# A change to a kernel

A Trainium2 kernel in Tile for eight cores. Each change is traced through the code before it is run; then its result is given, and at the end why.

## The inputs

From the reference program:

~~~python
D_MODEL = 2048
BATCH = 1
SEQ = 256
DEPTH = 1
ATTN_WIDTH = D_MODEL // 2
CONV_WIDTH = D_MODEL - ATTN_WIDTH
D_MIX = ATTN_WIDTH + CONV_WIDTH
DIFF_HEAD_DIM = 64
N_DIFF_HEADS = ATTN_WIDTH // (2 * DIFF_HEAD_DIM)
CONV_KERNEL = 31
Q_BLOCK = 128
PEER_HEADS = 8
PEER_KEYS = 128
N_EXPERTS = PEER_KEYS * PEER_KEYS
PEER_TOPK = 16
PEER_KEY_DIM = 256
PEER_TOK_BLOCK = 64
EPS = 1e-6
IN_COLS = 3 * ATTN_WIDTH + 2 * CONV_WIDTH
kernel_name = "hybrid_diffattn_conformer_peer_block"
_drawn_inputs = setup_float32
def setup_float32(seed: int = 0) -> dict:
    key = jax.random.key(0)
    ks = jax.random.split(key, 24)
    D = D_MODEL
    f32 = jnp.float32
    nrm = lambda k, shape, s: jax.random.normal(k, shape, f32) * s
    gain = lambda k, shape: 1.0 + nrm(k, shape, 0.05)
    return {
        "x": nrm(ks[0], (BATCH, SEQ, D), 1.0),
        "c": nrm(ks[1], (BATCH, D), 1.0),
        "w_ada": nrm(ks[2], (DEPTH, D, 6 * D), 0.2 * D ** -0.5),
        "b_ada": nrm(ks[3], (DEPTH, 6 * D), 0.01),
        "g_pre_mix": gain(ks[4], (DEPTH, D)),
        "g_post_mix": gain(ks[5], (DEPTH, D)),
        "g_pre_ffn": gain(ks[6], (DEPTH, D)),
        "g_post_ffn": gain(ks[7], (DEPTH, D)),
        "w_in": nrm(ks[8], (DEPTH, D, IN_COLS), D ** -0.5),
        "lambda_q1": nrm(ks[9], (DEPTH, DIFF_HEAD_DIM), 0.1),
        "lambda_k1": nrm(ks[10], (DEPTH, DIFF_HEAD_DIM), 0.1),
        "lambda_q2": nrm(ks[11], (DEPTH, DIFF_HEAD_DIM), 0.1),
        "lambda_k2": nrm(ks[12], (DEPTH, DIFF_HEAD_DIM), 0.1),
        "g_subln": gain(ks[13], (DEPTH, 2 * DIFF_HEAD_DIM)),
        "conv_w": nrm(ks[14], (DEPTH, CONV_KERNEL, CONV_WIDTH), CONV_KERNEL ** -0.5),
        "conv_b": nrm(ks[15], (DEPTH, CONV_WIDTH), 0.01),
        "conv_ln_g": gain(ks[16], (DEPTH, CONV_WIDTH)),
        "conv_ln_b": nrm(ks[17], (DEPTH, CONV_WIDTH), 0.01),
        "w_out": nrm(ks[18], (DEPTH, D_MIX, D), D_MIX ** -0.5),
        "peer_wq": nrm(ks[19], (DEPTH, D, PEER_HEADS * PEER_KEY_DIM), D ** -0.5),
        "peer_k1": nrm(ks[20], (DEPTH, PEER_KEYS, PEER_KEY_DIM // 2), (PEER_KEY_DIM // 2) ** -0.5),
        "peer_k2": nrm(ks[21], (DEPTH, PEER_KEYS, PEER_KEY_DIM // 2), (PEER_KEY_DIM // 2) ** -0.5),
        "peer_u": nrm(ks[22], (DEPTH, N_EXPERTS, D), D ** -0.5),
        "peer_v": nrm(ks[23], (DEPTH, N_EXPERTS, D), (PEER_HEADS * PEER_TOPK) ** -0.5),
    }
def setup_float32(seed=0):
    import zlib
    import numpy as np
    out = dict(_drawn_inputs(seed))
    spreads = {}
    factors = {'g_pre_mix': 3.672,
     'g_post_mix': 4.355,
     'g_post_ffn': 8.0,
     'lambda_q1': 8.0,
     'lambda_k1': 8.0,
     'lambda_k2': 31.777,
     'g_subln': 5.113,
     'conv_b': 8.0,
     'conv_ln_g': 5.733,
     'conv_ln_b': 8.0,
     'lambda_q2': 2.778}
    for name, (base, spread) in spreads.items():
        noise = np.random.default_rng([zlib.crc32(name.encode()), seed]).standard_normal(out[name].shape)
        drawn = base * np.exp(spread * noise) if base else spread * noise
        out[name] = __import__('jax').numpy.asarray(drawn.astype(out[name].dtype))
    for name, factor in factors.items():
        out[name] = (out[name] * factor).astype(out[name].dtype)
    return out
def setup_inputs():
    return {k: jnp.asarray(v).astype(jnp.bfloat16) for k, v in setup_float32(0).items()}
~~~

## The kernel

This version passes the check below.

~~~python
import contextlib
import numpy as np
from concourse import bass, mybir
F32 = mybir.dt.float32
BF = mybir.dt.bfloat16
U32 = mybir.dt.uint32
ACT = mybir.ActivationFunctionType
ALU = mybir.AluOpType
AX = mybir.AxisListType
GROUPS = [list(range(8))]
EPS = 1e-6
LAMBDA_INIT = 0.8 - 0.6 * 1.0
NT = 20
U_MID = 9
V_EARLY = 8
CORES = ("core_a", "core_b", "hbm")
TT = range(2)
def input_shard_spec():
    last2 = (None, CORES)
    return {
        "w_ada": (None, CORES, None),
        "c": last2,
        "g_post_mix": last2,
        "g_pre_ffn": last2,
        "g_post_ffn": last2,
        "conv_w": (None, None, CORES),
        "conv_b": last2,
        "conv_ln_g": last2,
        "conv_ln_b": last2,
        "w_out": (None, None, CORES),
        "peer_wq": (None, None, CORES),
        "peer_u": (None, CORES, None),
        "peer_v": (None, CORES, None),
    }
class Exchange:
    def __init__(self, tc, outs):
        self.ctx = tc.collective(replica_groups=GROUPS, shared_outs=outs, sems=len(outs))
        self.cc = self.ctx.__enter__()
        self.n = 0
    def send(self, out, in_, pattern, form="repeat"):
        sem = self.cc.sems[self.n]
        self.n += 1
        inc = self.cc.remote_dma_broadcast_einops(out, in_, remote_sem=sem, **{form: pattern})
        self.cc.wait_inc(sem, inc, acquire=[out])
    def close(self):
        self.ctx.__exit__(None, None, None)
def kernel(tc, ins, outs):
    nc = tc.nc
    v, s, g, pe, sp = nc.vector, nc.scalar, nc.gpsimd, nc.tensor, nc.sync
    dep = mybir.DependencyInfo(mybir.DependencyClass.Sync, mybir.DependencyReason.DATA)
    bulk = []
    def pace(ins_, depth=2, after=None):
        if len(bulk) >= depth:
            tc.add_manual_dep(ins_.ins, bulk[-depth].ins.name, dep, reason="pace")
        if after is not None:
            tc.add_manual_dep(ins_.ins, after.ins.name, dep, reason="keep the queue clear for an exchange")
        bulk.append(ins_)
    def bulk_load(out, in_, depth=2, after=None):
        pace(sp.dma_start(out=out, in_=in_), depth, after)
    with contextlib.ExitStack() as st:
        K = st.enter_context(tc.sbuf_pool(name="keep", bufs=1))
        W = st.enter_context(tc.sbuf_pool(name="work", bufs=1))
        PS = st.enter_context(tc.psum_pool(name="ps", bufs=2))
        st.enter_context(tc.manual_schedule())
        def u4(shape, dt, name):
            return K.tile(list(shape), dt, name=name, tag="u4", bufs=16)
        def v4(shape, dt, name):
            return K.tile(list(shape), dt, name=name, tag="v4", bufs=9)
        def o4(shape, dt, name):
            return K.tile(list(shape), dt, name=name, tag="o4", bufs=4)
        def w1(name, shape=(128, 256), dt=F32):
            return W.tile(list(shape), dt, name=name, tag="w1", bufs=10)
        def w2(name, shape=(128, 2, 256), dt=F32):
            return W.tile(list(shape), dt, name=name, tag="w2", bufs=5)
        def small(name, n=2, dt=F32):
            return K.tile([128, n], dt, name=name)
        def psum(tag, shape=(128, 512), dt=F32):
            return PS.tile(list(shape), dt, name=tag, bufs={"tr": 2, "mm": 4, "gg": 2}[tag])
        ident_f = K.tile([128, 128], F32, name="ident_f")
        g.memset(ident_f[:], 0.0)
        g.affine_select(out=ident_f[:], in_=ident_f[:], pattern=[[-1, 128]], compare_op=ALU.not_equal,
                        fill=1.0, base=0, channel_multiplier=1)
        m1g = K.tile([128, 8, 32], F32, name="m1g")
        ex = Exchange(tc, [m1g[:]])
        rowsC = K.tile([2, 128], BF, name="rowsC")
        s.dma_start(out=rowsC[:], in_=ins["c"].rearrange("o (r q) -> (o r) q", q=128))
        rowsA = K.tile([128, 128], BF, name="rowsA")
        rowsB = K.tile([128, 128], BF, name="rowsB")
        v.memset(rowsA[:], 0.0)
        v.memset(rowsB[:], 0.0)
        r128 = lambda ap: ap.rearrange("o (r q) -> (o r) q", q=128)
        ada_v = ins["w_ada"][0].rearrange("(k p) n -> p k n", p=128)
        def ada_load(i, start):
            pair = []
            for k in range(2):
                a = v4([128, 2048], BF, "ada")
                start(out=a[:], in_=ada_v[:, k, 2048 * i : 2048 * (i + 1)])
                pair.append(a)
            return pair
        adaA = [ada_load(i, sp.dma_start) for i in range(2)]
        s.dma_start(out=rowsA[0:32, :], in_=r128(ins["b_ada"][:, 0:4096]))
        s.dma_start(out=rowsA[32:48, :], in_=r128(ins["g_pre_mix"][:, :]))
        x_nat = [u4([128, 2048], BF, "x_nat") for _ in TT]
        for tt in TT:
            sp.dma_start(out=x_nat[tt][:], in_=ins["x"][0, 128 * tt : 128 * tt + 128, :])
        pid = sp.partition_id()
        gpid = g.partition_id()
        g.dma_start(out=rowsB[0:31, :], in_=ins["conv_w"][0])
        g.dma_start(out=rowsB[31:32, :], in_=ins["conv_b"][:, :])
        g.dma_start(out=rowsB[32:33, :], in_=ins["conv_ln_g"][:, :])
        g.dma_start(out=rowsB[33:34, :], in_=ins["conv_ln_b"][:, :])
        g.dma_start(out=rowsB[34:35, :], in_=ins["g_subln"][:, :])
        g.dma_start(out=rowsB[35:37, :], in_=r128(ins["g_post_mix"][:, :]))
        g.dma_start(out=rowsB[37:39, :], in_=r128(ins["g_pre_ffn"][:, :]))
        ident_b = K.tile([128, 128], BF, name="ident_b")
        v.tensor_copy(ident_b[:], ident_f[:])
        ones_f = K.tile([128, 128], F32, name="ones_f")
        v.memset(ones_f[:], 1.0)
        brow = K.tile([1, 4], F32, name="brow")
        v.memset(brow[:], 0.0)
        upad = W.tile([128, 286], F32, name="upad")
        v.memset(upad[:, 0:30], 0.0)
        uhl = W.tile([128, 2, 288], BF, name="uhl")
        v.memset(uhl[:, :, 0:30], 0.0)
        def rsqrt(out, in_, scale, tmp):
            v.tensor_scalar(tmp, in_, scale, EPS, ALU.mult, ALU.add)
            s.activation(tmp, tmp, ACT.Sqrt)
            v.reciprocal(out, tmp)
        def rsqrt_newton(out, in_, scale, tmp):
            yield v.tensor_scalar(in_, in_, scale, EPS, ALU.mult, ALU.add)
            yield v.tensor_scalar(out.bitcast(U32), in_.bitcast(U32), 1, None, ALU.logical_shift_right)
            yield v.tensor_scalar(out.bitcast(U32), out.bitcast(U32), -1.0, float(0x5F3759DF), ALU.mult, ALU.add)
            for _ in range(3):
                yield v.tensor_tensor(tmp, out, out, ALU.mult)
                yield v.scalar_tensor_tensor(tmp, tmp, -0.5, in_, ALU.mult, ALU.mult)
                yield v.scalar_tensor_tensor(out, tmp, 1.5, out, ALU.add, ALU.mult)
        def bcast(cols, ps):
            for i, c_ in enumerate(cols):
                pe.matmul(ps[:, 128 * i : 128 * i + 128], c_.to_broadcast([128, 128]), ident_f[:], start=True, stop=True)
            return ps
        tp = psum("tr", (128, 2), BF)
        pe.transpose(tp[:], rowsC[:], ident_b[0:2, 0:2])
        cT = small("cT")
        v.tensor_copy(cT[:], tp[:])
        sig = small("sig")
        s.activation(sig[:], cT[:], ACT.Tanh, scale=0.5)
        v.tensor_scalar(sig[:], sig[:], 0.5, 0.5, ALU.mult, ALU.add)
        cs = small("cs")
        v.tensor_tensor(cs[:], sig[:], cT[:], ALU.mult)
        chl = K.tile([128, 2, 2], BF, name="chl")
        v.tensor_copy(chl[:, :, 0], cs[:])
        v.tensor_tensor(chl[:, :, 1], cs[:], chl[:, :, 0], ALU.subtract)
        def ada_mm(ps, cb0, a):
            for cb in range(16):
                for k in range(2):
                    pe.matmul(ps[:, cb0 + cb, :], a[k][:, 128 * cb : 128 * cb + 128], chl[:, k, :],
                              start=(k == 0), stop=(k == 1))
        mp1 = psum("mm", (128, 32, 2))
        ada_mm(mp1, 0, adaA[0])
        tp = psum("tr", (128, 128), BF)
        pe.transpose(tp[:], rowsA[:], ident_b[:])
        vecA = K.tile([128, 64], F32, name="vecA")
        v.tensor_copy(vecA[:], tp[:, 0:64])
        ada_mm(mp1, 16, adaA[1])
        m1p = small("m1p", 32)
        m1r = v.tensor_reduce(m1p[:], mp1[:], AX.X, ALU.add)
        ex.send(m1g[:], m1p[:], "R p f -> S p R f")
        ex.close()
        win = {}
        win_v = ins["w_in"][0].rearrange("(k p) n -> p k n", p=128)
        for j in (4, 3, 0, 1, 2):
            win[j] = v4([128, 16, 128], BF, "win")
            for k in range(0, 16, 8):
                bulk_load(win[j][:, k : k + 8], win_v[:, k : k + 8, bass.ds(pid * 128 + 1024 * j, 128)], after=m1r if bulk else None)
        g.dma_start(out=rowsB[39:41, :], in_=r128(ins["g_post_ffn"][:, :]))
        g.dma_start(
            out=rowsB[41:49, :],
            in_=ins["b_ada"][0, 4096:12288].rearrange("(q n) -> q n", q=4)[:, bass.ds(gpid * 256, 256)]
            .rearrange("q (r n) -> q r n", n=128),
        )
        lamv = K.tile([1, 4, 64], BF, name="lamv")
        for i, n in enumerate(("lambda_q1", "lambda_k1", "lambda_q2", "lambda_k2")):
            g.dma_start(out=lamv[:, i, :], in_=ins[n][:, :])
        tab = nc.inline_tensor(
            np.array([[2.0 ** -(i + 1), 16.0 * i] for i in range(8)], np.float32), name="core_tab"
        )
        g.dma_start(out=brow[:, 1:3], in_=tab[bass.ds(gpid, 1), :])
        ssx = small("ssx")
        for tt in TT:
            junk = K.tile([128, 2048], BF, name="junk", tag="h2")
            s.activation(junk[:], x_nat[tt][:], ACT.Square, accum_out=ssx[:, tt : tt + 1])
        xT = [u4([128, 8, 256], BF, "xT") for _ in range(2)]
        def x_transpose(q, copy):
            tp = psum("tr", (128, 4, 256), BF)
            for i in range(4):
                for tt in TT:
                    pe.transpose(tp[:, i, 128 * tt : 128 * tt + 128],
                                 x_nat[tt][:, 128 * (4 * q + i) : 128 * (4 * q + i + 1)], ident_b[:])
            copy(xT[q // 2][:, 4 * (q % 2) : 4 * (q % 2) + 4, :], tp[:])
        x_transpose(0, v.tensor_copy)
        mod1 = small("mod1", 32)
        v.tensor_reduce(mod1[:], m1g[:].rearrange("p r f -> p f r"), AX.X, ALU.add)
        v.tensor_tensor(mod1[:], mod1[:], vecA[:, 0:32], ALU.add)
        gs = small("gs", 16)
        v.scalar_tensor_tensor(gs[:], mod1[:, 16:32], 1.0, vecA[:, 32:48], ALU.add, ALU.mult)
        x_transpose(1, v.tensor_copy)
        hh = K.tile([128, 16, 2, 258], BF, name="hh", tag="b16")
        v.tensor_copy(hh[:, :, 0, 256], mod1[:, 0:16])
        v.tensor_tensor(hh[:, :, 0, 257], mod1[:, 0:16], hh[:, :, 0, 256], ALU.subtract)
        x_transpose(2, s.copy)
        x_transpose(3, v.tensor_copy)
        xd = lambda d: xT[d // 8][:, d % 8, :]
        rx, rtmp = small("rx"), small("rtmp")
        ssq = small("ssq")
        v.tensor_copy(ssq[:], ssx[:])
        newton = rsqrt_newton(rx[:], ssq[:], 1.0 / 2048, rtmp[:])
        for d in range(16):
            next(newton, None)
            if d % 4 == 3:
                g.tensor_scalar(hh[:, d, 0, 0:256], xd(d), gs[:, d : d + 1], None, ALU.mult)
            else:
                s.activation(hh[:, d, 0, 0:256], xd(d), ACT.Copy, scale=gs[:, d : d + 1])
            v.scalar_tensor_tensor(hh[:, d, 1, 0:256], xd(d), gs[:, d : d + 1], hh[:, d, 0, 0:256], ALU.mult, ALU.subtract)
        rel = K.tile([128, 384], F32, name="rel")
        ks = [slice(0, 128), slice(128, 384)]
        for tt in TT:
            n = 128 * (tt + 1)
            g.iota(rel[:, ks[tt]], pattern=[[1, n]], base=-128 * tt, channel_multiplier=-1,
                   allow_small_or_imprecise_dtypes=True)
            g.affine_select(out=rel[:, ks[tt]], in_=rel[:, ks[tt]], pattern=[[-1, n]], compare_op=ALU.is_ge,
                            fill=-1e30, base=128 * tt, channel_multiplier=1)
        iota16 = small("iota16", 16)
        g.iota(iota16[:], pattern=[[1, 16]], base=0, channel_multiplier=0, allow_small_or_imprecise_dtypes=True)
        iota128 = o4([128, 128, 16], BF, "iota128")
        g.iota(iota128[:], pattern=[[1, 128], [0, 16]], base=0, channel_multiplier=0,
               allow_small_or_imprecise_dtypes=True)
        tokrel = small("tokrel", 16)
        g.iota(tokrel[:], pattern=[[1, 16]], base=0, channel_multiplier=-1, allow_small_or_imprecise_dtypes=True)
        x_own = K.tile([128, 2, 256], BF, name="x_own")
        sp.dma_start(
            out=x_own[:],
            in_=ins["x"][0].rearrange("(a p) d -> p a d", p=128)[:, :, bass.ds(pid * 256, 256)],
        )
        k12 = K.tile([128, 2, 128], BF, name="k12")
        sp.dma_start(out=k12[:, 0, :], in_=ins["peer_k1"][0])
        sp.dma_start(out=k12[:, 1, :], in_=ins["peer_k2"][0])
        UT, V = {}, {}
        uv, vvw = ins["peer_u"][0], ins["peer_v"][0]
        def u_load(b):
            UT[b] = u4([128, 16, 128], BF, "ut")
            pace(sp.dma_start_transpose(out=UT[b][:], in_=uv[128 * b : 128 * b + 128, :]))
        def v_load(b, **kw):
            V[b] = (u4 if (5 <= b < 11 or b == 15) else v4)([128, 2048], BF, "V")
            bulk_load(V[b][:], vvw[128 * b : 128 * b + 128, :], **kw)
        def w256(name):
            out = []
            for i in range(2):
                w_ = v4([128, 8, 256], BF, name)
                bulk_load(w_[:], ins[name][0, 1024 * i : 1024 * i + 1024, :].rearrange("(k p) n -> p k n", p=128))
                out.append(w_)
            return out
        wout = w256("w_out")
        ada2 = [ada_load(2, bulk_load)]
        def proj_t(j, ps=None, ds=range(16)):
            ps = ps or psum("mm", (128, 258))
            for d in ds:
                pe.matmul(ps[:], win[j][:, d, :], hh[:, d, 0, :], start=(d == 0), stop=False, skip_group_check=True)
                pe.matmul(ps[:, 0:256], win[j][:, d, :], hh[:, d, 1, 0:256], start=False, stop=(d == 15), skip_group_check=True)
            return ps
        def evac(ps, name):
            b_ = W.tile([128, 1], F32, name="pb", bufs=5)
            v.tensor_reduce(b_[:], ps[:, 256:258], AX.X, ALU.add)
            t_ = w1(name)
            v.tensor_tensor(t_[:], ps[:, 0:256], rb[:], ALU.mult)
            return t_, b_
        gate_ps = proj_t(4)
        rbp = bcast([rx[:, 0:1], rx[:, 1:2]], psum("gg", (128, 256)))
        rb = K.tile([128, 256], F32, name="rb")
        s.copy(rb[:], rbp[:])
        tp = psum("tr", (128, 128), BF)
        pe.transpose(tp[:], rowsB[:], ident_b[:])
        vec = K.tile([128, 64], F32, name="vec")
        s.copy(vec[:], tp[:, 0:64])
        gt_, gb_ = evac(gate_ps, "gt_")
        gbh = small("gbh", 1)
        v.tensor_scalar(gbh[:], gb_[:], 0.5, None, ALU.mult)
        s.activation(gt_[:], gt_[:], ACT.Tanh, scale=0.5, bias=gbh[:])
        dg = u4([128, 16, 128], BF, "dg"), u4([128, 16, 128], BF, "dg")
        for j in range(NT):
            if j % 2:
                s.activation(dg[j // 16][:, j % 16, :], ident_b[:], ACT.Copy, scale=vec[:, j : j + 1])
            else:
                v.tensor_scalar(dg[j // 16][:, j % 16, :], ident_b[:], vec[:, j : j + 1], None, ALU.mult)
        v.tensor_scalar(gt_[:], gt_[:], 0.5, 0.5, ALU.mult, ALU.add)
        a_ps = proj_t(3)
        lp = K.tile([1, 2, 64], F32, name="lp")
        v.tensor_tensor(lp[:], lamv[:, 0:4:2, :], lamv[:, 1:4:2, :], ALU.mult)
        ls = K.tile([1, 2], F32, name="ls")
        v.tensor_reduce(ls[:], lp[:], AX.X, ALU.add)
        s.activation(ls[:], ls[:], ACT.Exp)
        v.tensor_scalar(brow[:, 0:1], ls[:, 0:1], ls[:, 1:2], LAMBDA_INIT, ALU.subtract, ALU.add)
        ps = psum("tr", (128, 4))
        pe.matmul(ps[:], ones_f[0:1, :], brow[:], start=True, stop=True)
        core = small("core", 4)
        v.tensor_copy(core[:], ps[:])
        neg_lam = small("neg_lam", 1)
        v.tensor_scalar(neg_lam[:], core[:, 0:1], -1.0, None, ALU.mult)
        gsub = small("gsub", 1)
        v.tensor_scalar(gsub[:], vec[:, 34:35], 1.0 - LAMBDA_INIT, None, ALU.mult)
        v.tensor_scalar(rel[:], rel[:], core[:, 1:2], None, ALU.mult)
        at_, ab_ = evac(a_ps, "at_")
        v.scalar_tensor_tensor(upad[:, 30:286], at_[:], ab_[:], gt_[:], ALU.add, ALU.mult)
        v.tensor_copy(uhl[:, 0, 30:286], upad[:, 30:286])
        v.tensor_tensor(uhl[:, 1, 30:286], upad[:, 30:286], uhl[:, 0, 30:286], ALU.subtract)
        q_ps = proj_t(0)
        cps = psum("gg", (128, 256))
        for j in range(NT):
            for hl in range(2):
                pe.matmul(cps[:], dg[j // 16][:, j % 16, :], uhl[:, hl, j : j + 256], start=(j + hl == 0), stop=(j + hl == NT))
        acc = [[w1("acc"), w1("acc")] for _ in range(2)]
        last = [None, None]
        for n, j in enumerate(range(NT, 31)):
            c_ = n % 2
            if n < 2:
                v.tensor_scalar(acc[c_][0][:], upad[:, j : j + 256], vec[:, j : j + 1], vec[:, 31:32] if n == 0 else None,
                                ALU.mult, ALU.add if n == 0 else ALU.bypass)
                last[c_] = acc[c_][0]
            else:
                nxt = acc[c_][(n // 2) % 2]
                v.scalar_tensor_tensor(nxt[:], upad[:, j : j + 256], vec[:, j : j + 1], last[c_][:], ALU.mult, ALU.add)
                last[c_] = nxt
        v.tensor_tensor(last[0][:], last[0][:], last[1][:], ALU.add)
        qt_, qb_ = evac(q_ps, "qt_")
        qT = qt_
        s.activation(qT[:], qt_[:], ACT.Identity, bias=qb_[:])
        k_ps = proj_t(1, ds=range(7))
        yc = w2("yc")
        v.tensor_tensor(yc[:, 0, :], cps[:], last[0][:], ALU.add)
        s.activation(yc[:, 1, :], yc[:, 0, :], ACT.Square)
        ps = psum("gg", (128, 4))
        for tt in TT:
            for i in range(2):
                pe.matmul(ps[:, 2 * tt + i : 2 * tt + i + 1], yc[:, i, 128 * tt : 128 * tt + 128], ones_f[:, 0:1], start=True, stop=True)
        cst = small("cst", 4)
        v.tensor_copy(cst[:], ps[:])
        proj_t(1, k_ps, range(7, 16))
        csg = K.tile([128, 8, 4], F32, name="csg")
        yg = {}
        for src in (1, 0):
            for hl in range(2):
                yg[src, hl] = u4([128, 8, 256], BF, "yg")
        m2g = K.tile([128, 8, 6], F32, name="m2g")
        xsg = K.tile([128, 8, 6], F32, name="xsg")
        h2 = K.tile([128, 2, 8, 2, 256], BF, name="h2", tag="h2")
        ex = Exchange(tc, [csg[:], yg[1, 0][:], yg[1, 1][:], m2g[:], yg[0, 0][:], yg[0, 1][:], xsg[:], h2[:, 0], h2[:, 1]])
        ex.send(csg[:], cst[:], "R p f -> S p R f")
        kt_, kb_ = evac(k_ps, "kt_")
        kT = kt_
        s.activation(kT[:], kt_[:], ACT.Identity, bias=kb_[:])
        sps = [psum("gg", (128, 384)), psum("mm", (128, 384))]
        v_ps = proj_t(2, ds=range(5))
        for m in range(2):
            for tt in TT:
                pe.matmul(sps[m][:, ks[tt]], qT[64 * m : 64 * m + 64, 128 * tt : 128 * tt + 128],
                          kT[64 * m : 64 * m + 64, 0 : 128 * (tt + 1)], start=True, stop=True)
        proj_t(2, v_ps, range(5, 16))
        ct = K.tile([128, 2, 2], F32, name="ct")
        cr = v.tensor_reduce(ct[:].rearrange("p a b -> p (a b)"), csg[:].rearrange("p r f -> p f r"), AX.X, ALU.add)
        mean = small("mean")
        v.tensor_scalar(mean[:], ct[:, :, 0], 1.0 / 1024, None, ALU.mult)
        var = small("var")
        v.tensor_tensor(var[:], mean[:], mean[:], ALU.mult)
        v.scalar_tensor_tensor(var[:], ct[:, :, 1], 1.0 / 1024, var[:], ALU.mult, ALU.subtract)
        crs = small("crs")
        newton = rsqrt_newton(crs[:], var[:], 1.0, rtmp[:])
        sc = [w2("sc", (128, 384)) for _ in range(2)]
        mx, z_ = K.tile([128, 2, 2], F32, name="mx"), K.tile([128, 2, 2], F32, name="z_")
        for m in range(2):
            next(newton)
            v.scalar_tensor_tensor(sc[m][:], sps[m][:], 0.125, rel[:], ALU.mult, ALU.add)
        for m in range(2):
            for tt in TT:
                next(newton)
                v.tensor_reduce(mx[:, tt, m : m + 1], sc[m][:, ks[tt]], AX.X, ALU.max, negate=True)
        for _ in newton:
            pass
        for m in range(2):
            for tt in TT:
                s.activation(sc[m][:, ks[tt]], sc[m][:, ks[tt]], ACT.Exp, bias=mx[:, tt, m : m + 1], accum_out=z_[:, tt, m : m + 1])
        nmr = small("nmr")
        v.scalar_tensor_tensor(nmr[:], mean[:], -1.0, crs[:], ALU.mult, ALU.mult)
        b12 = psum("mm", (128, 2, 256))
        bcast([crs[:, 0:1], crs[:, 1:2]], b12[:, 0, :])
        bcast([nmr[:, 0:1], nmr[:, 1:2]], b12[:, 1, :])
        yn = w1("yn")
        v.tensor_tensor(yn[:], yc[:, 0, :], b12[:, 0, :], ALU.mult)
        vt_, vb_ = evac(v_ps, "vt_")
        v.tensor_tensor(yn[:], yn[:], b12[:, 1, :], ALU.add)
        s.activation(vt_[:], vt_[:], ACT.Identity, bias=vb_[:])
        tp = psum("tr", (128, 2, 128))
        for tt in TT:
            pe.transpose(tp[:, tt, :], vt_[:, 128 * tt : 128 * tt + 128], ident_f[:])
        vv = w1("vv", (128, 2, 128))
        v.tensor_scalar(yn[:], yn[:], vec[:, 32:33], vec[:, 33:34], ALU.mult, ALU.add)
        ys = w1("ys")
        s.activation(ys[:], yn[:], ACT.Tanh, scale=0.5)
        v.tensor_scalar(ys[:], ys[:], 0.5, 0.5, ALU.mult, ALU.add)
        v.tensor_tensor(ys[:], ys[:], yn[:], ALU.mult)
        yhl = {k: K.tile([128, 256], BF, name=f"yhl{k[0]}{k[1]}") for k in yg}
        def send_y(src, y):
            v.tensor_copy(yhl[src, 0][:], y)
            ex.send(yg[src, 0][:], yhl[src, 0][:], "R p t -> S p R t")
            v.tensor_tensor(yhl[src, 1][:], y, yhl[src, 0][:], ALU.subtract)
            ex.send(yg[src, 1][:], yhl[src, 1][:], "R p t -> S p R t")
        send_y(1, ys[:])
        s.copy(vv[:], tp[:])
        dummy = K.tile([1, 1], F32, name="dummy")
        s.activation(dummy[:], ones_f[0:1, 0:1], ACT.Sqrt)
        v.reciprocal(z_[:].rearrange("p a b -> p (a b)"), z_[:].rearrange("p a b -> p (a b)"))
        v.tensor_scalar(z_[:, :, 1], z_[:, :, 1], neg_lam[:], None, ALU.mult)
        for tt in TT:
            v.tensor_scalar(sc[0][:, ks[tt]], sc[0][:, ks[tt]], z_[:, tt, 0:1], None, ALU.mult)
        for tt in TT:
            v.scalar_tensor_tensor(sc[0][:, ks[tt]], sc[1][:, ks[tt]], z_[:, tt, 1:2], sc[0][:, ks[tt]], ALU.mult, ALU.add)
        tp = psum("tr", (128, 3, 128))
        for i in range(3):
            pe.transpose(tp[:, i, :], sc[0][:, 128 * i : 128 * i + 128], ident_f[:])
        aT = W.tile([128, 3, 128], F32, name="aT")
        s.copy(aT[:], tp[:])
        mp2 = psum("mm", (128, 48, 2))
        ada_mm(mp2, 0, ada2[0])
        op = psum("gg", (128, 2, 128))
        for tt in TT:
            for kb in range(tt + 1):
                pe.matmul(op[:, tt, :], aT[:, tt + kb, :], vv[:, kb, :], start=(kb == 0), stop=(kb == tt))
        ada2 += [ada_load(i, bulk_load) for i in (3, 4)]
        wq = w256("peer_wq")
        ada_mm(mp2, 16, ada2[1])
        for b in range(V_EARLY):
            v_load(b)
        so, ro, to = small("so"), small("ro"), small("to")
        jo = w1("jo", (128, 2, 128))
        for tt in TT:
            s.activation(jo[:, tt, :], op[:, tt, :], ACT.Square, accum_out=so[:, tt : tt + 1])
        rsqrt(ro[:], so[:], 1.0 / 128, to[:])
        on = w1("on", (128, 2, 128))
        tp = psum("tr", (128, 2, 128))
        for tt in TT:
            v.tensor_scalar(on[:, tt, :], op[:, tt, :], ro[:, tt : tt + 1], None, ALU.mult)
            pe.transpose(tp[:, tt, :], on[:, tt, :], ident_f[:])
        ya = w1("ya")
        v.tensor_scalar(ya[:], tp[:].rearrange("p a b -> p (a b)"), gsub[:], None, ALU.mult)
        def m2_cols(out, ps, q):
            v.tensor_reduce(out, ps[:, 16 * q : 16 * q + 16, :].rearrange("p (s j) h -> p s j h", j=2), AX.X, ALU.add)
        send_y(0, ya[:])
        ada_mm(mp2, 32, ada2[2])
        m2p = K.tile([128, 8, 6], F32, name="m2p")
        for q in range(3):
            m2_cols(m2p[:, :, 2 * q : 2 * q + 2], mp2, q)
        ex.n, n_m2 = 3, ex.n
        ex.send(m2g[:], m2p[:], "R p S f -> S p R f", "rearrange")
        ex.n = 6
        tp = psum("tr", (128, 2, 128), BF)
        pe.transpose(tp[:, 0, :], k12[:, 0, :], ident_b[:])
        pe.transpose(tp[:, 1, :], k12[:, 1, :], ident_b[:])
        keyT = K.tile([128, 2, 128], F32, name="keyT")
        s.copy(keyT[:], tp[:])
        mo = K.tile([128, 3, 2], F32, name="mo")
        v.tensor_reduce(mo[:].rearrange("p a b -> p (a b)"), m2g[:].rearrange("p r f -> p f r"), AX.X, ALU.add)
        v.tensor_tensor(mo[:].rearrange("p a b -> p (a b)"), mo[:].rearrange("p a b -> p (a b)"), vec[:, 41:47], ALU.add)
        cm = small("cm")
        v.tensor_tensor(cm[:], mo[:, 0, :], vec[:, 35:37], ALU.mult)
        gs2 = small("gs2")
        v.scalar_tensor_tensor(gs2[:], mo[:, 2, :], 1.0, vec[:, 37:39], ALU.add, ALU.mult)
        mx_ps = [psum("mm", (128, 256)) for _ in TT]
        def out_mm(src, hl, tt):
            for r in range(8):
                pe.matmul(mx_ps[tt][:], yg[src, hl][:, r, 128 * tt : 128 * tt + 128], wout[src][:, r, :],
                          start=(src == 1 and r + hl == 0), stop=(src == 0 and r + hl == 8))
        for hl in range(2):
            for tt in TT:
                out_mm(1, hl, tt)
        cmp_ = bcast([cm[:, 0:1], cm[:, 1:2]], psum("gg", (128, 256)))
        cmb = K.tile([128, 256], F32, name="cmb")
        s.copy(cmb[:], cmp_[:])
        for tt in TT:
            for hl in range(2):
                out_mm(0, hl, tt)
        mt = w2("mt")
        xst = K.tile([128, 2, 3], F32, name="xst")
        for tt in TT:
            v.tensor_tensor(mt[:, tt, :], mx_ps[tt][:], cmb[:], ALU.mult)
            j1, j2, j3 = w1("j1"), w1("j2"), w1("j3")
            s.activation(j1[:], mx_ps[tt][:], ACT.Square, accum_out=xst[:, tt, 0:1])
            v.scalar_tensor_tensor(j2[:], mt[:, tt, :], 1.0, x_own[:, tt, :], ALU.mult, ALU.mult, accum_out=xst[:, tt, 1:2])
            s.activation(j3[:], mt[:, tt, :], ACT.Square, accum_out=xst[:, tt, 2:3])
        ex.send(xsg[:], xst[:].rearrange("p a b -> p (a b)"), "R p f -> S p R f")
        xs = K.tile([128, 2, 3], F32, name="xs")
        v.tensor_reduce(xs[:].rearrange("p a b -> p (a b)"), xsg[:].rearrange("p r f -> p f r"), AX.X, ALU.add)
        rm, t1, r1 = small("rm"), small("t1"), small("r1")
        rsqrt(rm[:], xs[:, :, 0], 1.0 / 2048, rtmp[:])
        x1, h2n = w2("x1"), w2("h2n")
        v.tensor_tensor(t1[:], rm[:], xs[:, :, 2], ALU.mult)
        v.scalar_tensor_tensor(x1[:, 0, :], mt[:, 0, :], rm[:, 0:1], x_own[:, 0, :], ALU.mult, ALU.add)
        v.scalar_tensor_tensor(t1[:], xs[:, :, 1], 2.0, t1[:], ALU.mult, ALU.add)
        v.tensor_tensor(t1[:], t1[:], rm[:], ALU.mult)
        v.tensor_tensor(t1[:], t1[:], ssx[:], ALU.add)
        v.tensor_scalar(rtmp[:], t1[:], 1.0 / 2048, EPS, ALU.mult, ALU.add)
        s.activation(rtmp[:], rtmp[:], ACT.Sqrt)
        v.scalar_tensor_tensor(x1[:, 1, :], mt[:, 1, :], rm[:, 1:2], x_own[:, 1, :], ALU.mult, ALU.add)
        v.reciprocal(r1[:], rtmp[:])
        hps = [psum("gg", (128, 256)) for _ in range(2)]
        for tt in TT:
            v.tensor_scalar(h2n[:, tt, :], x1[:, tt, :], r1[:, tt : tt + 1], None, ALU.mult)
            for j in range(2):
                pe.transpose(hps[j][:, 128 * tt : 128 * tt + 128], h2n[:, tt, 128 * j : 128 * j + 128], ident_f[:])
        h2o = [K.tile([128, 2, 256], BF, name=f"h2o{hl}") for hl in range(2)]
        h32 = w2("h32")
        for j in range(2):
            s.activation(h2o[0][:, j, :], hps[j][:], ACT.Identity, scale=gs2[:, j : j + 1], bias=mo[:, 1, j : j + 1])
        for j in (1, 0):
            v.tensor_scalar(h32[:, j, :], hps[j][:], gs2[:, j : j + 1], mo[:, 1, j : j + 1], ALU.mult, ALU.add)
        ex.send(h2[:, 0], h2o[0][:], "R p j t -> S p R j t")
        v.tensor_tensor(h2o[1][:], h32[:], h2o[0][:], ALU.subtract)
        ex.send(h2[:, 1], h2o[1][:], "R p j t -> S p R j t")
        ex.close()
        s.activation(dummy[:], ones_f[0:1, 0:1], ACT.Gelu)
        x1n = K.tile([128, 2, 256], BF, name="x1n")
        s.copy(x1n[:], x1[:])
        for b in range(U_MID):
            u_load(b)
        qp = [psum("mm", (128, 256)) for _ in range(2)]
        for hl in range(2):
            for d in range(16):
                for i in range(2):
                    pe.matmul(qp[i][:], wq[d // 8][:, d % 8, 128 * i : 128 * i + 128], h2[:, hl, d // 2, d % 2, :],
                              start=(hl + d == 0), stop=(hl + d == 16))
        qh = [w1("qh") for _ in range(2)]
        s.copy(qh[0][:], qp[0][:])
        v.tensor_copy(qh[1][:], qp[1][:])
        ga = K.tile([128, 2, 16, 256], BF, name="ga", tag="b16")
        ge, act = ga[:, 0], ga[:, 1]
        def u_matmul(b):
            ps = psum("mm", (128, 256))
            for d in range(16):
                pe.matmul(ps[:], UT[b][:, d, :], h2[:, 0, d // 2, d % 2, :], start=(d == 0), stop=(d == 15))
            s.activation(ge[:, b, :], ps[:], ACT.Gelu)
        def top16(jobs):
            for vals, idx, src, tmp in jobs:
                v.max(vals[:, 0:8], src)
            for vals, idx, src, tmp in jobs:
                v.match_replace(tmp, vals[:, 0:8], src, -1e30)
            for vals, idx, src, tmp in jobs:
                v.max(vals[:, 8:16], tmp)
            for vals, idx, src, tmp in jobs:
                v.max_index(idx[:, 0:8], vals[:, 0:8], src)
            for vals, idx, src, tmp in jobs:
                v.max_index(idx[:, 8:16], vals[:, 8:16], tmp)
        tv = K.tile([128, 2, 3, 16], F32, name="tv")
        ti = K.tile([128, 2, 3, 16], U32, name="ti")
        jobs = []
        for tt in TT:
            ps = psum("gg", (128, 2, 128))
            ss = w1("ss", (128, 2, 128))
            for i in range(2):
                pe.matmul(ps[:, i, :], qh[i][:, 128 * tt : 128 * tt + 128], keyT[:, i, :], start=True, stop=True)
                jobs.append((tv[:, tt, i, :], ti[:, tt, i, :], ps[:, i, :], ss[:, i, :]))
        top16(jobs)
        for b in range(4):
            u_matmul(b)
        cand = w2("cand")
        candt = w2("candt")
        for tt in TT:
            v.tensor_tensor(cand[:, tt, :].rearrange("p (a b) -> p a b", a=16),
                            tv[:, tt, 0, :].unsqueeze(2).to_broadcast([128, 16, 16]),
                            tv[:, tt, 1, :].unsqueeze(1).to_broadcast([128, 16, 16]), ALU.add)
        top16([(tv[:, tt, 2, :], ti[:, tt, 2, :], cand[:, tt, :], candt[:, tt, :]) for tt in TT])
        et = K.tile([128, 2, 16], F32, name="et")
        en = K.tile([128, 2, 16], F32, name="en")
        ez = small("ez")
        v.tensor_tensor(et[:], tv[:, :, 2, :], tv[:, :, 2, 0:1].to_broadcast([128, 2, 16]), ALU.subtract)
        s.activation(et[:], et[:], ACT.Tanh, scale=0.5)
        pi = K.tile([128, 2, 2, 16], U32, name="pi")
        pf = K.tile([128, 2, 2, 16], F32, name="pf")
        tf = K.tile([128, 2, 2, 16], F32, name="tf")
        v.tensor_scalar(pi[:, :, 0, :], ti[:, :, 2, :], 4, None, ALU.logical_shift_right)
        v.tensor_scalar(pi[:, :, 1, :], ti[:, :, 2, :], 15, None, ALU.bitwise_and)
        v.tensor_copy(tf[:], ti[:, :, 0:2, :])
        v.tensor_copy(pf[:], pi[:])
        eqa = [w2("eqa", (128, 2, 16, 16)) for _ in TT]
        for tt in TT:
            v.tensor_tensor(eqa[tt][:].rearrange("p i k j -> p (i k) j"),
                            pf[:, tt].rearrange("p i k -> p (i k)").unsqueeze(2).to_broadcast([128, 32, 16]),
                            iota16[:].unsqueeze(1).to_broadcast([128, 32, 16]), ALU.is_equal)
        rt = K.tile([128, 2, 3, 16], BF, name="rt")
        for tt in TT:
            v.tensor_tensor(eqa[tt][:], eqa[tt][:], tf[:, tt].unsqueeze(2).to_broadcast([128, 2, 16, 16]), ALU.mult)
        v.tensor_scalar(en[:], et[:], -1.0, 1.0, ALU.mult, ALU.add)
        v.reciprocal(en[:], en[:])
        v.scalar_tensor_tensor(et[:], et[:], 1.0, en[:], ALU.add, ALU.mult)
        v.tensor_reduce(ez[:], et[:], AX.X, ALU.add)
        with nc.allow_low_precision(reason="sum of one small integer and zeros"):
            for tt in TT:
                v.tensor_reduce(rt[:, tt, 0:2, :], eqa[tt][:], AX.X, ALU.add)
        v.reciprocal(ez[:], ez[:])
        v.tensor_tensor(rt[:, :, 2, :], et[:], ez[:].unsqueeze(2).to_broadcast([128, 2, 16]), ALU.mult)
        rta = K.tile([128, 8, 2, 3, 16], BF, name="rta")
        ex = Exchange(tc, [rta[:]])
        ex.send(rta[:], rt[:], "R p a f k -> S p R a f k")
        ex.close()
        for b in range(U_MID, 16):
            u_load(b)
        for b in range(4, 7):
            u_matmul(b)
        selp = small("selp", 16)
        v.tensor_scalar(selp[:], tokrel[:], core[:, 2:3], None, ALU.add)
        sel = small("sel", 16, BF)
        v.tensor_scalar(sel[:], selp[:], 0.0, None, ALU.is_equal)
        rtb = K.tile([128, 2, 3, 8, 16], BF, name="rtb")
        for tt in TT:
            v.tensor_copy(rtb[:, tt], rta[:, :, tt].rearrange("p h f k -> p f h k"))
        slp = psum("gg", (128, 2, 3, 16))
        for tt in TT:
            for f in range(3):
                pe.matmul(slp[:, tt, f, :], rtb[:, tt, f].rearrange("p h k -> p (h k)"), sel[:], start=True, stop=True)
        sl = K.tile([128, 2, 3, 16], BF, name="sl")
        v.tensor_copy(sl[:], slp[:])
        gr = [K.tile([128, 8, 16, 16], BF, name=f"gr{tt}") for tt in TT]
        ex = Exchange(tc, [t_[:] for t_ in gr])
        for tt in TT:
            bc = lambda f: sl[:, tt, f, :].unsqueeze(1).to_broadcast([128, 128, 16])
            o2 = o4([128, 128, 16], BF, "o2")
            v.tensor_tensor(o2[:], iota128[:], bc(1), ALU.is_equal)
            o1 = o4([128, 128, 16], BF, "o1")
            v.tensor_tensor(o1[:], iota128[:], bc(0), ALU.is_equal)
            v.tensor_tensor(o1[:], o1[:], bc(2), ALU.mult)
            for b in (7, 8) if tt == 0 else (9, 10):
                u_matmul(b)
            gsn = o4([128, 8, 16, 16], BF, "gsn")
            for c4 in range(4):
                gp = psum("gg", (128, 4, 128))
                for t in range(4):
                    pe.matmul(gp[:, t, :], o2[:, :, 4 * c4 + t], o1[:, :, 4 * c4 + t], start=True, stop=True)
                dst = gsn[:, :, :, 4 * c4 : 4 * c4 + 4].rearrange("p c b t -> p t (c b)")
                if c4 % 2:
                    s.copy(dst, gp[:])
                else:
                    v.tensor_copy(dst, gp[:])
            ex.send(gr[tt][:].rearrange("p c b t -> p c (b t)"), gsn[:].rearrange("p c b t -> p c (b t)"),
                    "R p S f -> S p R f", "rearrange")
        ex.close()
        ada3 = ada_load(5, bulk_load)
        for b in range(V_EARLY, 16):
            v_load(b)
        for b in range(11, 14):
            u_matmul(b)
        mp3 = psum("gg", (128, 16, 2))
        ada_mm(mp3, 0, ada3)
        m3p = K.tile([128, 8, 2], F32, name="m3p")
        m2_cols(m3p[:], mp3, 0)
        for b in range(14, 16):
            u_matmul(b)
        s.activation(dummy[:], ones_f[0:1, 0:1], ACT.Sqrt)
        m3g = K.tile([128, 8, 2], F32, name="m3g")
        x1a = [u4([128, 8, 256], BF, "x1a") for _ in TT]
        ffr = [u4([128, 8, 256], BF, "ffr") for _ in TT]
        fia2 = K.tile([128, 2, 8, 129], F32, name="fia2", tag="h2")
        ex = Exchange(tc, [m3g[:], x1a[0][:], x1a[1][:], ffr[0][:], fia2[:, 0], ffr[1][:], fia2[:, 1]])
        ex.send(m3g[:], m3p[:], "R p S f -> S p R f", "rearrange")
        for tt in TT:
            ex.send(x1a[tt][:], x1n[:, tt, :], "R p d -> S p R d")
        def gate_act(tt, b0, n):
            bs, ts = slice(b0, b0 + n), slice(128 * tt, 128 * tt + 128)
            v.tensor_tensor(act[:, bs, ts].rearrange("p b (r t) -> p b r t", r=8),
                            ge[:, bs, ts].rearrange("p b (r t) -> p b r t", r=8),
                            gr[tt][:, :, bs, :].rearrange("p r b t -> p b r t"), ALU.mult)
        ffp = [u4([128, 8, 256], BF, "ffp") for _ in TT]
        def v_out(tt, dc, ps):
            for i, copy in enumerate((s.copy, v.tensor_copy)):
                copy(ffp[tt][:, 2 * dc + i, :], ps[:, 256 * i : 256 * i + 256])
        def v_mm(tt, dc, b, ps):
            pe.matmul(ps[:], act[:, b, 128 * tt : 128 * tt + 128], V[b][:, 512 * dc : 512 * dc + 512], start=(b == 0), stop=(b == 15))
        for tt in TT:
            for h in range(4):
                gate_act(tt, 4 * h, 4)
        ps0 = [psum("mm", (128, 512)) for _ in range(4)]
        for b in range(16):
            for dc in range(4):
                v_mm(0, dc, b, ps0[dc])
        for dc in range(4):
            v_out(0, dc, ps0[dc])
        ex.send(ffr[0][:], ffp[0][:], "R p S f -> S p R f", "rearrange")
        mo3 = small("mo3")
        v.tensor_reduce(mo3[:], m3g[:].rearrange("p r f -> p f r"), AX.X, ALU.add)
        v.tensor_tensor(mo3[:], mo3[:], vec[:, 47:49], ALU.add)
        cf = small("cf")
        v.tensor_tensor(cf[:], mo3[:], vec[:, 39:41], ALU.mult)
        def v_dc(tt, dc, tag):
            ps = psum(tag, (128, 512))
            for b in range(16):
                v_mm(tt, dc, b, ps)
            v_out(tt, dc, ps)
        def reduce_ff(tt):
            fp = psum("tr", (128, 256))
            for r in range(8):
                pe.matmul(fp[:], ident_b[:], ffr[tt][:, r, :], start=(r == 0), stop=(r == 7))
            fin = K.tile([128, 129], F32, name=f"fin{tt}")
            jf = w1("jf")
            s.activation(jf[:], fp[:], ACT.Square, accum_out=fin[:, 128:129])
            v.tensor_tensor(fin[:, 0:128].bitcast(BF), fp[:], cfb[:], ALU.mult)
            ex.send(fia2[:, tt], fin[:], "R p f -> S p R f")
        def finish(tt):
            fia = fia2[:, tt]
            sf, rf = small(f"sf{tt}", 1), small(f"rf{tt}", 1)
            v.tensor_reduce(sf[:], fia[:, :, 128:129].rearrange("p r o -> p (r o)"), AX.X, ALU.add)
            rsqrt(rf[:], sf[:], 1.0 / 2048, rtmp[:, tt : tt + 1])
            oo = u4([128, 8, 256], BF, "oo")
            for h in range(2):
                hs = slice(4 * h, 4 * h + 4)
                f = fia[:, hs, 0:128].bitcast(BF)
                if h == 0:
                    v.scalar_tensor_tensor(oo[:, hs], f, rf[:], x1a[tt][:, hs], ALU.mult, ALU.add)
                    fs = w2("fs", (128, 4, 256), BF)
                    s.activation(fs[:], fia[:, 4:8, 0:128].bitcast(BF), ACT.Copy, scale=rf[:])
                else:
                    v.tensor_tensor(oo[:, hs], fs[:], x1a[tt][:, hs], ALU.add)
                sp.dma_start(out=outs[0][0, 128 * tt : 128 * tt + 128, 1024 * h : 1024 * h + 1024],
                             in_=oo[:, hs].rearrange("p a b -> p (a b)"))
        v_dc(1, 0, "gg")
        cfp = bcast([cf[:, 0:1], cf[:, 1:2]], psum("tr", (128, 256)))
        cfb = K.tile([128, 256], F32, name="cfb")
        s.copy(cfb[:], cfp[:])
        v_dc(1, 1, "gg")
        reduce_ff(0)
        v_dc(1, 2, "mm")
        finish(0)
        v_dc(1, 3, "mm")
        ex.send(ffr[1][:], ffp[1][:], "R p S f -> S p R f", "rearrange")
        reduce_ff(1)
        finish(1)
        ex.close()
~~~

## The check

Each version is built for the chip and then run in the instruction-level simulator with its race detector on. The run must end, and the outputs must be finite and agree with the reference within bounds. A version can fail by a data race, a semaphore race, a deadlock, NaN or inf, wrong values, a read of memory that it has not written, or a refusal by the build. The simulator fills memory that was never written with NaN and refuses most reads of bytes that still belong to an earlier tile. Tile gives a tile its slot at its first write; tiles of one tag take their slots in the order in which the code first writes them, while other ready work may be reordered; a deadlock over slots is found when the kernel is built.

## Change 1, to the kernel above

~~~diff
--- before.py
+++ after.py
@@ -80,6 +80,21 @@
         g.memset(ident_f[:], 0.0)
         g.affine_select(out=ident_f[:], in_=ident_f[:], pattern=[[-1, 128]], compare_op=ALU.not_equal,
                         fill=1.0, base=0, channel_multiplier=1)
+        rel = K.tile([128, 384], F32, name="rel")
+        ks = [slice(0, 128), slice(128, 384)]
+        for tt in TT:
+            n = 128 * (tt + 1)
+            g.iota(rel[:, ks[tt]], pattern=[[1, n]], base=-128 * tt, channel_multiplier=-1,
+                   allow_small_or_imprecise_dtypes=True)
+            g.affine_select(out=rel[:, ks[tt]], in_=rel[:, ks[tt]], pattern=[[-1, n]], compare_op=ALU.is_ge,
+                            fill=-1e30, base=128 * tt, channel_multiplier=1)
+        iota16 = small("iota16", 16)
+        g.iota(iota16[:], pattern=[[1, 16]], base=0, channel_multiplier=0, allow_small_or_imprecise_dtypes=True)
+        iota128 = o4([128, 128, 16], BF, "iota128")
+        g.iota(iota128[:], pattern=[[1, 128], [0, 16]], base=0, channel_multiplier=0,
+               allow_small_or_imprecise_dtypes=True)
+        tokrel = small("tokrel", 16)
+        g.iota(tokrel[:], pattern=[[1, 16]], base=0, channel_multiplier=-1, allow_small_or_imprecise_dtypes=True)
         m1g = K.tile([128, 8, 32], F32, name="m1g")
         ex = Exchange(tc, [m1g[:]])
         rowsC = K.tile([2, 128], BF, name="rowsC")
@@ -126,14 +141,14 @@
             v.tensor_scalar(tmp, in_, scale, EPS, ALU.mult, ALU.add)
             s.activation(tmp, tmp, ACT.Sqrt)
             v.reciprocal(out, tmp)
-        def rsqrt_newton(out, in_, scale, tmp):
-            yield v.tensor_scalar(in_, in_, scale, EPS, ALU.mult, ALU.add)
+        def rsqrt_newton(e, out, in_, scale, tmp, eps=EPS):
+            yield e.tensor_scalar(in_, in_, scale, eps, ALU.mult, ALU.add)
             yield v.tensor_scalar(out.bitcast(U32), in_.bitcast(U32), 1, None, ALU.logical_shift_right)
-            yield v.tensor_scalar(out.bitcast(U32), out.bitcast(U32), -1.0, float(0x5F3759DF), ALU.mult, ALU.add)
-            for _ in range(3):
-                yield v.tensor_tensor(tmp, out, out, ALU.mult)
-                yield v.scalar_tensor_tensor(tmp, tmp, -0.5, in_, ALU.mult, ALU.mult)
-                yield v.scalar_tensor_tensor(out, tmp, 1.5, out, ALU.add, ALU.mult)
+            yield v.tensor_scalar(out.bitcast(U32), out.bitcast(U32), -1.0, float(0x5F1FFFF9), ALU.mult, ALU.add)
+            for a, b in ((-0.703952253, 1.681913), (-0.5, 1.5)):
+                yield e.tensor_tensor(tmp, out, out, ALU.mult)
+                yield e.scalar_tensor_tensor(tmp, tmp, a, in_, ALU.mult, ALU.mult)
+                yield e.scalar_tensor_tensor(out, tmp, b, out, ALU.add, ALU.mult)
         def bcast(cols, ps):
             for i, c_ in enumerate(cols):
                 pe.matmul(ps[:, 128 * i : 128 * i + 128], c_.to_broadcast([128, 128]), ident_f[:], start=True, stop=True)
@@ -171,7 +186,7 @@
         for j in (4, 3, 0, 1, 2):
             win[j] = v4([128, 16, 128], BF, "win")
             for k in range(0, 16, 8):
-                bulk_load(win[j][:, k : k + 8], win_v[:, k : k + 8, bass.ds(pid * 128 + 1024 * j, 128)], after=m1r if bulk else None)
+                bulk_load(win[j][:, k : k + 8], win_v[:, k : k + 8, bass.ds(pid * 128 + 1024 * j, 128)], after=m1r)
         g.dma_start(out=rowsB[39:41, :], in_=r128(ins["g_post_ffn"][:, :]))
         g.dma_start(
             out=rowsB[41:49, :],
@@ -186,56 +201,44 @@
         )
         g.dma_start(out=brow[:, 1:3], in_=tab[bass.ds(gpid, 1), :])
         ssx = small("ssx")
-        for tt in TT:
+        def x_square(tt):
             junk = K.tile([128, 2048], BF, name="junk", tag="h2")
             s.activation(junk[:], x_nat[tt][:], ACT.Square, accum_out=ssx[:, tt : tt + 1])
+        x_square(0)
         xT = [u4([128, 8, 256], BF, "xT") for _ in range(2)]
-        def x_transpose(q, copy):
-            tp = psum("tr", (128, 4, 256), BF)
-            for i in range(4):
-                for tt in TT:
-                    pe.transpose(tp[:, i, 128 * tt : 128 * tt + 128],
-                                 x_nat[tt][:, 128 * (4 * q + i) : 128 * (4 * q + i + 1)], ident_b[:])
-            copy(xT[q // 2][:, 4 * (q % 2) : 4 * (q % 2) + 4, :], tp[:])
-        x_transpose(0, v.tensor_copy)
+        def x_transpose(tt, q, copy):
+            tp = psum("tr", (128, 8, 128), BF)
+            for i in range(8):
+                pe.transpose(tp[:, i, :], x_nat[tt][:, 128 * (8 * q + i) : 128 * (8 * q + i + 1)], ident_b[:])
+            copy(xT[q][:, :, 128 * tt : 128 * tt + 128], tp[:])
+        x_transpose(0, 0, v.tensor_copy)
+        x_transpose(0, 1, v.tensor_copy)
         mod1 = small("mod1", 32)
         v.tensor_reduce(mod1[:], m1g[:].rearrange("p r f -> p f r"), AX.X, ALU.add)
         v.tensor_tensor(mod1[:], mod1[:], vecA[:, 0:32], ALU.add)
         gs = small("gs", 16)
         v.scalar_tensor_tensor(gs[:], mod1[:, 16:32], 1.0, vecA[:, 32:48], ALU.add, ALU.mult)
-        x_transpose(1, v.tensor_copy)
+        x_transpose(1, 0, v.tensor_copy)
+        x_transpose(1, 1, s.copy)
         hh = K.tile([128, 16, 2, 258], BF, name="hh", tag="b16")
         v.tensor_copy(hh[:, :, 0, 256], mod1[:, 0:16])
         v.tensor_tensor(hh[:, :, 0, 257], mod1[:, 0:16], hh[:, :, 0, 256], ALU.subtract)
-        x_transpose(2, s.copy)
-        x_transpose(3, v.tensor_copy)
         xd = lambda d: xT[d // 8][:, d % 8, :]
+        for d in range(16):
+            hi, lo, gd = hh[:, d, 0, 0:256], hh[:, d, 1, 0:256], gs[:, d : d + 1]
+            pool = d in (3, 8, 14)
+            if pool:
+                g.tensor_scalar(hi, xd(d), gd, None, ALU.mult)
+                g.scalar_tensor_tensor(lo, xd(d), gd, hi, ALU.mult, ALU.subtract)
+            else:
+                s.activation(hi, xd(d), ACT.Copy, scale=gd)
+                v.scalar_tensor_tensor(lo, xd(d), gd, hi, ALU.mult, ALU.subtract)
+        x_square(1)
         rx, rtmp = small("rx"), small("rtmp")
         ssq = small("ssq")
         v.tensor_copy(ssq[:], ssx[:])
-        newton = rsqrt_newton(rx[:], ssq[:], 1.0 / 2048, rtmp[:])
-        for d in range(16):
-            next(newton, None)
-            if d % 4 == 3:
-                g.tensor_scalar(hh[:, d, 0, 0:256], xd(d), gs[:, d : d + 1], None, ALU.mult)
-            else:
-                s.activation(hh[:, d, 0, 0:256], xd(d), ACT.Copy, scale=gs[:, d : d + 1])
-            v.scalar_tensor_tensor(hh[:, d, 1, 0:256], xd(d), gs[:, d : d + 1], hh[:, d, 0, 0:256], ALU.mult, ALU.subtract)
-        rel = K.tile([128, 384], F32, name="rel")
-        ks = [slice(0, 128), slice(128, 384)]
-        for tt in TT:
-            n = 128 * (tt + 1)
-            g.iota(rel[:, ks[tt]], pattern=[[1, n]], base=-128 * tt, channel_multiplier=-1,
-                   allow_small_or_imprecise_dtypes=True)
-            g.affine_select(out=rel[:, ks[tt]], in_=rel[:, ks[tt]], pattern=[[-1, n]], compare_op=ALU.is_ge,
-                            fill=-1e30, base=128 * tt, channel_multiplier=1)
-        iota16 = small("iota16", 16)
-        g.iota(iota16[:], pattern=[[1, 16]], base=0, channel_multiplier=0, allow_small_or_imprecise_dtypes=True)
-        iota128 = o4([128, 128, 16], BF, "iota128")
-        g.iota(iota128[:], pattern=[[1, 128], [0, 16]], base=0, channel_multiplier=0,
-               allow_small_or_imprecise_dtypes=True)
-        tokrel = small("tokrel", 16)
-        g.iota(tokrel[:], pattern=[[1, 16]], base=0, channel_multiplier=-1, allow_small_or_imprecise_dtypes=True)
+        for _ in rsqrt_newton(v, rx[:], ssq[:], 1.0 / 2048, rtmp[:]):
+            pass
         x_own = K.tile([128, 2, 256], BF, name="x_own")
         sp.dma_start(
             out=x_own[:],
@@ -372,7 +375,7 @@
         v.tensor_tensor(var[:], mean[:], mean[:], ALU.mult)
         v.scalar_tensor_tensor(var[:], ct[:, :, 1], 1.0 / 1024, var[:], ALU.mult, ALU.subtract)
         crs = small("crs")
-        newton = rsqrt_newton(crs[:], var[:], 1.0, rtmp[:])
+        newton = rsqrt_newton(v, crs[:], var[:], 1.0, rtmp[:])
         sc = [w2("sc", (128, 384)) for _ in range(2)]
         mx, z_ = K.tile([128, 2, 2], F32, name="mx"), K.tile([128, 2, 2], F32, name="z_")
         for m in range(2):
~~~

### Trace

1. The diff, hunk by hunk.
- Hunk 1 moves the `rel`, `ks`, `iota16`, `iota128` and `tokrel` block to just after `ident_f`. Pool engine only; tag `o4` for `iota128`.
- Hunk 2 gives `rsqrt_newton` an engine `e` and an `eps`, a new magic constant, and two refinement rounds in place of three.
- Hunk 3 passes `after=m1r` to every `win` load, including the first.
- Hunk 4 splits the squares into `x_square(tt)`, reshapes `x_transpose` to one token tile and eight column blocks in tag `tr`, reorders the `hh` loop, puts `lo` for d = 3, 8, 14 on Pool, and runs the first Newton chain after the loop.
- Hunk 5 passes `v` at the second Newton call.

2. Moved constants. The names used are `K`, `TT`, `small`, `o4`, `g`, `ALU`; `def o4` and `def small` stand above the block. Tag `o4` has 4 slots; `iota128` is still its first written tile, and `o2`, `o1`, `gsn` follow as before. For tt=0, n=128 matches `slice(0, 128)`; for tt=1, n=256 matches `slice(128, 384)`. The first readers are `v.tensor_scalar(rel[:], rel[:], core[:, 1:2], ...)` for `rel`, and much later lines for the others, all after the writes. Each `affine_select` reads what the preceding Pool `iota` wrote; those are tile dependencies, so the semaphore comes from the framework. No tile size changes, so space is unchanged.

3. Does the delay on Pool trap anything? Pool's later work includes the `rowsB` loads, then `lamv` and `tab`. Before them Pool now also runs the moved iotas and selects on fresh tiles, which wait for nothing outside Pool. Delay only.

4. Newton arithmetic. With input z near 1, z's bits are 0x3F800000, shifted to 0x1FC00000. The second line gives 0x5F1FFFF9 - 0x1FC00000 = about 0x3F5FFFF9, roughly 0.875. The VectorE page says integers are computed in fp32, exact only below 2^24; here the numbers lie near 2^30, where the step is 64 to 128 bits of the pattern, a relative change of about 1e-5 in the guess. Round 1 with z = 1: tmp = 0.7656; times -0.703952 gives -0.5390; plus 1.681913 gives 1.1429; times 0.875 gives 1.00006. Round 2: tmp = 1.00012, times -0.5, plus 1.5, gives 0.99994; times 1.00006 gives 1.0000000 to about 1e-8.

5. Is z = 1 a lucky point? Try z = 2: bits 0x40000000, shifted 0x20000000, guess 0x3F1FFFF9, about 0.625. tmp = 0.3906; times -0.703952 times 2 = -0.5500; plus 1.681913 = 1.1319; times 0.625 = 0.70745 against 0.70711, error 4.9e-4. The second round squares it: 1.5 times 2.4e-7, about 4e-7. Try z = 1.5: shifted pattern 0x1FE00000, guess 0x3F3FFFF9, 0.75; tmp 0.5625, times 1.5 times -0.703952 = -0.5940, plus 1.681913 = 1.0879, times 0.75 = 0.81595 against 0.81650, error 6.7e-4, then about 7e-7. That is far below bf16 rounding, so dropping the third round costs no meaningful accuracy.

6. Count of yields. The generator now yields 3 + 2·3 = 9 times. The second user calls `next(newton)` without a default: 2 times beside `scalar_tensor_tensor` and 4 times beside `tensor_reduce`, 6 in all. Since 6 < 9, no `StopIteration`; `for _ in newton: pass` emits the other three before `nmr` reads `crs`. Had fewer than six remained, the trace would have raised. The first user drains the generator wholly before `bcast([rx...])`. Both callers use the five-argument form, and `rtmp` is a two-column tile in both.

7. First `win` load. `after=m1r` makes the SP queue wait on the vector reduction. Can that reduction need something SP issues later? `m1r` reads `mp1`, written by `ada_mm` from `adaA` and `chl`. `adaA` loads are SP instructions issued earlier, `chl` comes from `rowsC`, loaded on the ACT queue. `x_nat` loads are also earlier on SP. Nothing behind the wait feeds it. Slots in `v4`: 4 for `adaA` plus 5 for `win` make 9, so no slot wait arises.

8. Transposes. `psum("tr", (128, 8, 128), BF)` is 8·128·2 = 2048 bytes, one bank. First trip (tt=0, q=0): blocks i = 0..7 read columns 0..1023 and the copy fills `xT[0][:, :, 0:128]`. Last (1,1): columns 1024..2047 fill `xT[1][:, :, 128:256]`. `xd(d)` is `xT[d // 8][:, d % 8, :]`, so d = 8 + i meets q = 1, block i; the mapping agrees. All 256 columns of both tiles are written before the loop. First writes of `xT` keep the order xT[0], xT[1]. The PSUM page's pairing rule for 2-byte transposes is met: each run is 128 elements starting on a 256-byte multiple.

9. Slot order in `tr`, two slots: call (1,0) waits for the vector copy of (0,0), call (1,1) for the vector copy of (0,1). Both copies precede the `mod1` reduction on the vector queue, so they do not depend on the exchange. `s.copy` of (1,1) needs only PE. The rotation cannot close a cycle.

10. The `hh` loop. d = 0: ACT writes `hi`, the vector engine writes `lo` from `hi`. d = 3, 8, 14: Pool writes both; d = 15 returns to ACT and vector. Is `g.scalar_tensor_tensor` legal? `xd(d)`, `gd`, `hi`, `lo` are all SBUF, so the ban on PSUM for Pool is untouched. The Trainium skill does not say that this form is refused on GpSimd; availability of the builder method there is the open point. The scalar `gd` is a [128,1] column, as in the neighbouring Pool `tensor_scalar`. The read of `hi` right after its Pool write is partition by partition and tracked by the tile.

11. Does `lo` keep its meaning? It is x·gs minus the bf16 `hi`, the same formula. `proj_t` reads `hh[:, d, 0, :]` (258 columns) and `hh[:, d, 1, 0:256]`. Columns 256 and 257 of half 0 come from the two vector lines on `mod1`; half 1's last two are never read. Complete.

12. Squares. `x_square(0)` fills `ssx[:, 0:1]`, `x_square(1)` fills column 1 after the loop, and `v.tensor_copy(ssq[:], ssx[:])` comes after both. The two `junk` tiles share the single `h2` slot, both written by ACT, with the first having no reader; the second can take the slot once the first write ends. `h2` itself comes later. `x_nat[1]` simply lives longer in `u4`, where 16 slots leave room: x_nat 2, xT 2, dg 2, yg 4, plus three V, make 13 before the first `ut`.

13. Weighing. Every moved producer still precedes its reader, the yield count suffices, and the rounding stays small. The riskiest new access is Pool's `lo` write from a Pool-written `hi`; it is closed for ordering by the tile dependency on `hh`, and for placement by both being SBUF. What is left is a chance that the build refuses that Pool instruction. The forecast is a pass.

Verdict before the run: it passes the check (chance of passing: 86 in 100).

### Result

The version was refused by the build.

~~~text
ValueError: I-338: Engine Pool is invalid for TensorScalarPtr instruction. Must be DVE. A scalar_tensor_tensor runs only on the Vector engine (DVE), and the compiler refuses the program. Use nc.vector.scalar_tensor_tensor
~~~

## Trying a fix

The message I-338 says that Pool may not run the TensorScalarPtr instruction that a `scalar_tensor_tensor` becomes; only the Vector engine may. The one such call on `g` is the changed line `g.scalar_tensor_tensor(lo, xd(d), gd, hi, ALU.mult, ALU.subtract)`, reached first at d = 3, then at 8 and 14. Step 10 left this legality open, and the operands being in SBUF does not decide it. `rsqrt_newton` also calls `e.scalar_tensor_tensor`, but both of its callers pass `v`, so it is legal. A repair can write `lo` for those three columns with the same formula on the Vector engine. Pool keeps `hi`, whose `g.tensor_scalar` the passing kernel already used. Splitting `lo` into two Pool instructions would need a further fp32 tile, so changing the engine of the one refused line is smaller.

~~~diff
--- before.py
+++ after.py
@@ -230,5 +230,5 @@
             if pool:
                 g.tensor_scalar(hi, xd(d), gd, None, ALU.mult)
-                g.scalar_tensor_tensor(lo, xd(d), gd, hi, ALU.mult, ALU.subtract)
+                v.scalar_tensor_tensor(lo, xd(d), gd, hi, ALU.mult, ALU.subtract)
             else:
                 s.activation(hi, xd(d), ACT.Copy, scale=gd)
~~~

No `scalar_tensor_tensor` is left on Pool. The patched line reads `hi` across engines, from Pool to Vector, through the tracked tile `hh`, as the passing kernel did at d = 3. No tile, slot or semaphore count changes. What remains is a second fault hidden by the refusal: the two-round Newton accuracy, the reshaped transposes or the first `win` load's wait on `m1r`. Steps 5, 7 and 8 hold for these, so a pass is likely. Chance of passing: 93 in 100.

The patched version passed the check.

The run confirms that moving the one refused call to `v` closes the refusal and that no second fault was hidden; it was not run on a chip. The patch cures the fault for the check. It gives up one part of the change, Pool's share of `lo` at d = 3, 8 and 14; Pool still writes `hi` there. No other printed line needs mending.

## Why change 1 failed

The rule is printed in the message: it names only the engine, so the placement of the operands cannot satisfy it. Before the change the kernel kept to it, because the `hh` loop wrote `lo` on `v` for every d, also where Pool wrote `hi`, and every other `scalar_tensor_tensor` was on `v` too.

On a chip. The build refuses this version, so no program exists and nothing reaches a chip.

The trace in hindsight. Step 10 went wrong. It asked whether `g.scalar_tensor_tensor` was legal and answered from where the operands lie: "all SBUF, so the ban on PSUM for Pool is untouched". Which engines the instruction runs on is a separate question, and the step left it as "the open point". Step 13 then named the build's refusal as the remaining risk and still forecast a pass at 86.

The code before the change hinted at the limit: at d % 4 == 3 it put only `g.tensor_scalar` on Pool and kept `lo` on `v.scalar_tensor_tensor`. That pattern is a hint, not a proof.

Two counts hold. Step 4 put the fp32 step near 2^30 at 64 to 128: the constant 0x5F1FFFF9, about 1.60e9, lies above 2^30, where the step is 128, and the result 0x3F5FFFF9, about 1.06e9, lies just below it, where the step is 64. Step 12 counted thirteen `u4` tiles with "three V"; `5 <= b < 11` with `V_EARLY = 8` does give three before the first `ut`. The patched version passed with both parts unchanged. Steps 4 and 5 rounded too early in the first Newton round: it gives about 1.00008 for z = 1, 0.70747 for z = 2 and 0.81597 for z = 1.5, not 1.00006, 0.70745 and 0.81595. The errors after the second round keep the size stated, so the conclusion on accuracy does not change.

To carry over. When a change moves an operation to another engine, check that this engine accepts that instruction, apart from whether it can reach the operands; a `scalar_tensor_tensor` moved from Vector to Pool is refused even with every operand in SBUF.
